# A change to a kernel

A Trainium2 kernel in Tile. Each change is traced through the code before it is run; then its result is given, and at the end why.

## The inputs

From the reference program:

~~~python
D_MODEL = 1024
BATCH = 1
SEQ = 2048
DEPTH = 1
DEC_BATCH = 8
DEC_SEQ = 4
PAST_LEN = 4096
PAGE_SIZE = 128
D_MIX = D_MODEL
N_HEADS_ATT = 8
HEAD_DIM = 64
D_ATT = N_HEADS_ATT * HEAD_DIM
N_GROUPS_SGU = 8
SGU_GROUP_DIM = 64
D_SGU = N_GROUPS_SGU * SGU_GROUP_DIM
CHUNK = 128
BRANCHES = ((128, 1), (512, 4), (2048, 16))
WINDOW = max(w for w, _ in BRANCHES)
Q_BLOCK = 128
N_BUCKETS = 32
MAX_DISTANCE = WINDOW
D_FF = -(-8 * D_MODEL // (3 * 256)) * 256
D_IN = 3 * D_ATT + 2 * D_SGU
EPS = 1e-6
NEG_INF = -1e30
kernel_name = "hymba_dilated_sgu_decoder_step"
_drawn_inputs = setup_inputs
def setup_inputs(seed: int = 0) -> dict:
    key = jax.random.key(seed)
    ks = jax.random.split(key, 20)
    wb = min(WINDOW, PAST_LEN)
    f32 = jnp.float32
    nrm = lambda k, shape: jax.random.normal(k, shape, dtype=f32)
    return {
        "x_prompt": nrm(ks[0], (BATCH, SEQ, D_MODEL)),
        "x_sample": nrm(ks[1], (DEC_BATCH, DEC_SEQ, D_MODEL)),
        "cache_k_win": nrm(ks[2], (DEPTH, DEC_BATCH, wb, N_HEADS_ATT, HEAD_DIM)),
        "cache_v_win": nrm(ks[3], (DEPTH, DEC_BATCH, wb, N_HEADS_ATT, HEAD_DIM)),
        "norm1_g": 1.0 + 0.02 * nrm(ks[4], (DEPTH, D_MODEL)),
        "w_in": nrm(ks[5], (DEPTH, D_MODEL, D_IN)) * D_MODEL ** -0.5,
        "sgu_ln_g": 1.0 + 0.02 * nrm(ks[6], (DEPTH, D_SGU)),
        "sgu_ln_b": 0.02 * nrm(ks[7], (DEPTH, D_SGU)),
        "sgu_w": nrm(ks[8], (DEPTH, N_GROUPS_SGU, CHUNK, CHUNK)) * CHUNK ** -0.5,
        "sgu_b": 1.0 + 0.02 * nrm(ks[9], (DEPTH, N_GROUPS_SGU, CHUNK)),
        "w_out": nrm(ks[10], (DEPTH, D_MIX, D_MODEL)) * D_MIX ** -0.5,
        "norm2_g": 1.0 + 0.02 * nrm(ks[11], (DEPTH, D_MODEL)),
        "w_gate": nrm(ks[12], (DEPTH, D_MODEL, D_FF)) * D_MODEL ** -0.5,
        "w_up": nrm(ks[13], (DEPTH, D_MODEL, D_FF)) * D_MODEL ** -0.5,
        "w_down": nrm(ks[14], (DEPTH, D_FF, D_MODEL)) * D_FF ** -0.5,
        "rel_bias": 0.5 * nrm(ks[15], (N_BUCKETS, N_HEADS_ATT)),
        "final_g": 1.0 + 0.02 * nrm(ks[16], (D_MODEL,)),
    }
def setup_inputs(seed=0):
    import zlib
    import numpy as np
    out = dict(_drawn_inputs(seed))
    spreads = {}
    factors = {'norm1_g': 2.871,
     'sgu_ln_g': 2.743,
     'sgu_ln_b': 2.849,
     'sgu_b': 4.716,
     'norm2_g': 4.571,
     'final_g': 2.854}
    for name, (base, spread) in spreads.items():
        noise = np.random.default_rng([zlib.crc32(name.encode()), seed]).standard_normal(out[name].shape)
        drawn = base * np.exp(spread * noise) if base else spread * noise
        out[name] = jnp.asarray(drawn.astype(out[name].dtype))
    for name, factor in factors.items():
        out[name] = (out[name] * factor).astype(out[name].dtype)
    return out
~~~

## The kernel

This version passes the check below. Parts that the changes do not touch are left out, as marked.

~~~python
import math
from contextlib import ExitStack
import numpy as np
import concourse.bass as bass
import concourse.tile as tile
from concourse import mybir
from concourse._compat import with_exitstack
from concourse.masks import make_identity
F32 = mybir.dt.float32
F32R = mybir.dt.float32r
AF = mybir.ActivationFunctionType
OP = mybir.AluOpType
# ... lines 13 to 16 left out
P = 128
T = 2048
NT = T // P
D = 1024
KD = D // P
H = 8
C = 64
DA = 512
# ... lines 25 to 27 left out
ST = 4
SR = SB * ST
# ... lines 30 to 40 left out
    def at(self, step, phase, fn, *args):
        self.events.append((step, self.PHASES.index(phase), self.n, fn, args))
        self.n += 1
# ... lines 44 to 49 left out
def hymba_step(ctx: ExitStack, tc: tile.TileContext, A: dict, O: dict):
    nc = tc.nc
    sync, act, dve, pool, pe = nc.sync, nc.scalar, nc.vector, nc.gpsimd, nc.tensor
    consts = ctx.enter_context(tc.tile_pool(name="consts", bufs=1))
# ... lines 54 to 56 left out
    turn = [0]
# ... lines 58 to 61 left out
    def ps_t(which=None):
        if which is None:
            which = turn[0]
            turn[0] ^= 1
        return psum.tile([P, 512], F32, name="ps_t%d" % which, tag="t%d" % which, bufs=1)
# ... lines 67 to 80 left out
    ident = consts.tile([P, P], F32, name="ident")
# ... lines 82 to 85 left out
    def small(tag, width, bufs, rows=P):
        return consts.tile([P, width], F32, name=tag, tag=tag, bufs=bufs)[:rows]
    def split_sb(hi, lo, src, eng_hi=None, eng_lo=None):
        if eng_hi is None:
            act.activation(hi, src, AF.Copy)
        else:
            eng_hi.tensor_copy(hi, src)
        (eng_lo or pool).tensor_sub(lo, src, hi.bitcast(F32))
# ... lines 94 to 102 left out
    def rstd_of(r, ss, n, rows, width):
        v = small("rs_v", width, 4, rows) if width == 1 else small("rs_vw", NT, 2, rows)[:, 0:width]
# ... lines 105 to 108 left out
    at = plan.at
# ... lines 110 to 115 left out
    def wide_tile(name):
        return rp.tile([P, 4, 512], F32R, name=name, tag="wide", bufs=2)
# ... lines 118 to 120 left out
    xp = left.enter_context(tc.tile_pool(name="xp", bufs=8))
    wp = left.enter_context(tc.tile_pool(name="wp", bufs=8))
    gate_stack = ExitStack()
    gp = gate_stack.enter_context(tc.tile_pool(name="gp", bufs=1, side="right"))
    sp = left.enter_context(tc.tile_pool(name="sp", bufs=1))
    def big_raw():
        return gp.tile([P, KD, P], F32, name="xr", tag="xr", bufs=2)
    def quad_tile():
        return gp.tile([P, 4, DA], F32, name="un", tag="un", bufs=2)
    xT = {}
    def x_load(t):
        xT[t, "r"] = r = big_raw()
        sync.dma_start(r, A["x_promptT"][:, t * P:(t + 1) * P].rearrange("(k p) t -> p k t", p=P))
    def x_split(t, eng_lo=None):
        xh = xp.tile([P, KD, P], F32R, name="xh", tag="xh")
        xl = xp.tile([P, KD, P], F32R, name="xl", tag="xl")
        split_sb(xh, xl, xT.pop((t, "r")), eng_lo=eng_lo)
        xT[t] = (xh, xl)
    ORDER = ("qkugv", "ugqkv")
    COL = {"q": 0, "k": DA, "v": 2 * DA, "u": 3 * DA, "g": 4 * DA}
    W = {}
    def w_load(n):
        half, ki, k = n // (5 * KD), n // KD % 5, n % KD
        c0 = COL[ORDER[half][ki]]
        W[n, "r"] = r = raw_tile()
        sync.dma_start(r, A["w_in"][k * P:(k + 1) * P, c0:c0 + 512])
    def w_split(n):
        r, k = W.pop((n, "r")), n % KD
        wh = wp.tile([P, 512], F32R, name="wh", tag="wh")
        wl = wp.tile([P, 512], F32R, name="wl", tag="wl")
        act.activation(wh, r, AF.Copy, scale=g1c[:, k:k + 1])
        dve.scalar_tensor_tensor(wl, r, g1c[:, k:k + 1], wh.bitcast(F32), op0=OP.mult, op1=OP.subtract)
        W[n] = (wh, wl)
    ss = gp.tile([P, NT], F32, name="ss")
    xn = {}
    def norm1_load(t):
        xn[t] = quad_tile()[:, 0:2]
        sync.dma_start(xn[t], A["x_prompt"][t * P:(t + 1) * P, :].rearrange("p (a b) -> p a b", a=2))
    def norm1_square(t):
        x = xn.pop(t)
# ... lines 161 to 167 left out
    lng = gp.tile([P, DA], F32, name="lng")
    lnb = gp.tile([P, DA], F32, name="lnb")
# ... lines 170 to 173 left out
    def gate_loads():
        mask["w"] = big_raw()
        sync.dma_start(mask["w"], A["sgu_wT"])
        mask["c"] = big_raw()[:, 0]
        sync.dma_start(mask["c"], A["causal"])
        sync.dma_start(sgb, A["sgu_bT"])
        sync.dma_start(lng, dap(A["sgu_ln_g"], 0, [[0, P], [1, DA]]))
        sync.dma_start(lnb, dap(A["sgu_ln_b"], 0, [[0, P], [1, DA]]))
        dve.memset(wbd, 0.0)
        sync.dma_start(sgbs, dap(A["sgu_bT"], 0, [[0, SB], [H, ST], [1, H]]))
        sync.dma_start(cms, A["causal_s"])
    def gate_diagonal(b):
        sync.dma_start(wbd[b * ST:(b + 1) * ST, :, b * ST:(b + 1) * ST], A["sgu_wT"][0:ST, :, 0:ST])
    def gate_masks():
        dve.tensor_mul(mask["w"], mask["w"], mask["c"].unsqueeze(1).broadcast_to([P, H, P]))
        split_sb(wg_h, wg_l, mask["w"])
        dve.tensor_mul(wbd, wbd, cms.unsqueeze(1).broadcast_to([SR, H, SR]))
    xs = consts.tile([P, KD, 2 * SR], F32R, name="xs", tag="cats").rearrange("p k (a b) -> p k a b", a=2)
    rstds = gp.tile([2 * SR, 2], F32, name="rstds")
    sss = gp.tile([2 * SR, 1], F32, name="sss")
    vns = gp.tile([SR, DA], F32, name="vns")
    def sample_load():
        mask["xn"] = quad_tile()[0:2 * SR, 0:2]
        for a in range(2):
            sync.dma_start(mask["xn"][a * SR:(a + 1) * SR], A["x_sample"].rearrange("p (a b) -> p a b", a=2))
        mask["xr"] = big_raw()[:, 0:2].rearrange("p a (b t) -> p (a b) t", t=SR)
        sync.dma_start(mask["xr"], A["x_sampleT"].rearrange("(k p) t -> p k t", p=P))
    def sample_split():
        act.activation(mask["xn"], mask["xn"], AF.Square, accum_out=sss)
        rstd_of(rstds[:, 0:1], sss, D, 2 * SR, 1)
        dve.tensor_scalar(rstds[:, 1:2], rstds[:, 0:1], 0.125, None, op0=OP.mult)
        act.activation(xs[:, :, 0, :], mask["xr"], AF.Copy)
# ... lines 206 to 213 stand in the diff
                o.append(ps_o())
            outs[half, ki, gi] = o
# ... lines 216 to 221 stand in the diff
            pe.matmul(o[j], xl[:, k, :], wh, start=False, stop=(k == KD - 1))
        if len(GROUPS[gi]) == 2 and half == 0:
            for z, w_ in enumerate((wh, wl)):
                pe.matmul(o[2][0:2 * SR, :], xs[:, k].rearrange("p a b -> p (a b)"), w_, start=(k == 0 and z == 0),
                          stop=(k == KD - 1 and z == 1))
    zn = {}
    def scaled(key, ps, t):
        zn[key, t] = z = zn_tile()
        act.activation(z, ps, AF.Copy, scale=(rstdn if key == "q" else rstd)[:, t:t + 1])
    def transposed(which, key, t):
        z = zn[key, t]
        pt = ps_t(0)
        for j in range(4):
            pe.transpose(pt[:, j * P:(j + 1) * P], z[:, j * P:(j + 1) * P], ident)
        thl = zn[which, t] = pair_tile()
        act.activation(thl[:, 0], pt, AF.Copy)
        dve.tensor_sub(thl[:, 1], pt, thl[:, 0].bitcast(F32))
    def store_transposed(which, t):
        thl = zn.pop((which, t)).rearrange("p z (a t) -> p z a t", a=4)
# ... lines 241 to 244 left out
    def value_split(t):
        z = zn["v", t].rearrange("p (h c) -> p h c", h=H)
        vv = zn["vv", t] = pair_tile().rearrange("p z t -> p (z t)").rearrange("p (h z c) -> p h z c", h=H, z=2)
        split_sb(vv[:, :, 0, :], vv[:, :, 1, :], z, eng_hi=dve)
    def store_values(t):
        sync.dma_start(v_d[t * P:(t + 1) * P], zn.pop(("vv", t)).bitcast(F32))
    def layer_norm_a(src, rows):
        st = small("bn", 6, 2, rows)
        mv = small("mv", 2, 3, rows)
        dve.bn_stats(st, src)
        dve.bn_aggr(mv, st)
        v = small("ln_v", 1, 3, rows)
        r = small("ln_r", 1, 3, rows)
# ... lines 258 to 260 left out
    def layer_norm_b(src, rows, mv, v, r):
        newton(r, v)
        dve.scalar_tensor_tensor(src, src, mv[:, 0:1], lng[:rows], op0=OP.subtract, op1=OP.mult)
        act.activation(src, src, AF.Copy, scale=r)
# ... lines 265 to 267 left out
    def gate_norm_b(t):
        layer_norm_b(zn["g", t], P, *zn.pop(("ln", t)))
    def gate_split(t):
        if t % 4 == 0:
            vn[t // 4] = (wide_tile("vnh"), wide_tile("vnl"))
        vh, vl = vn[t // 4]
        split_sb(vh[:, t % 4], vl[:, t % 4], zn.pop(("g", t)))
    def scaled_u(ps, t):
        if t % 4 == 0:
            un[t // 4] = quad_tile()
        act.activation(un[t // 4][:, t % 4], ps, AF.Copy, scale=rstd[:, t:t + 1])
    def gates(g, g2):
        pt = ps_t(0)
        vh, vl = vn[g]
        for e in range(2):
            gg = g2 * 2 + e
            pg = pt[:, e * 256:(e + 1) * 256].rearrange("p (n c) -> p n c", n=4)
            for i, (w_, v_) in enumerate(((wg_h, vh), (wg_h, vl), (wg_l, vh))):
                pe.matmul(pg, w_[:, gg, :], v_[:, :, gg * C:(gg + 1) * C], start=(i == 0), stop=(i == 2))
        for e in range(2):
            gg = g2 * 2 + e
            u = un[g].rearrange("p n (g c) -> p n g c", g=H)[:, :, gg, :]
            dve.scalar_tensor_tensor(u, pt[:, e * 256:(e + 1) * 256].rearrange("p (n c) -> p n c", n=4),
                                     sgb[:, gg:gg + 1], u, op0=OP.add, op1=OP.mult)
    def gated(g, ct):
        zn["so", g, ct] = so = gp.tile([P, 512], F32, name="so", tag="so", bufs=2)
        pt = ps_t(0)
        for n in range(4):
            pe.transpose(pt[:, n * P:(n + 1) * P], un[g][:, n, ct * P:(ct + 1) * P], ident)
        act.activation(so, pt, AF.Copy)
    def store_gated(g, ct):
        sync.dma_start(cat_d[DA + ct * P:DA + (ct + 1) * P, g * 512:(g + 1) * 512], zn.pop(("so", g, ct)))
    def sample_rows(kind, ps):
# ... lines 301 to 306 left out
        act.activation(t_, ps[SR:2 * SR, :], AF.Copy, scale=sc[SR:2 * SR])
# ... lines 308 to 311 left out
    def sample_store(kind):
        z = zn["s", kind]
        sync.dma_start(zs_d["qkv".index(kind)], z)
        if kind != "q":
            sync.dma_start(dap(O[kind + "s"], (WB - ST) * DA, [[WB * DA, SB], [DA, ST], [1, DA]]), z)
# ... lines 317 to 320 left out
    def sample_gate():
        z = zn["s", "g"]
        sync.dma_start(O["sv"], z)
        pg = ps_t(0)
        for gg in range(H):
            cs = slice(gg * C, (gg + 1) * C)
            pe.matmul(pg[0:SR, cs], wbd[:, gg, :], z[:, cs], start=True, stop=True)
        for gg in range(H):
            cs = slice(gg * C, (gg + 1) * C)
            dve.scalar_tensor_tensor(vns[:, cs], pg[0:SR, cs], sgbs[:, gg:gg + 1], vns[:, cs], op0=OP.add, op1=OP.mult)
        sync.dma_start(cs_d[:, DA:D], vns)
    rb = gp.tile([33, H], F32, name="rb")
    bias_s = gp.tile([P, 3, 1, ST * H], F32, name="bias_s")
    tb = {}
    def table_loads():
        dve.memset(rb, 1.0)
        sync.dma_start(rb[0:32, :], A["rel_bias"])
        tb["12"] = big_raw().rearrange("p a b -> p (a b)")
        sync.dma_start(tb["12"][0:33, 0:768], A["oh12"])
        sync.dma_start(tb["12"][0:33, 768:1024], A["oh3"])
    def table(c0, n, dst):
        pt = ps_t(0)
        pe.matmul(pt[0:H, 0:n], rb, tb["12"][0:33, c0:c0 + n], start=True, stop=True)
        l_ = zn_tile()[0:H, 0:n]
        act.activation(l_, pt[0:H, 0:n], AF.Copy, scale=-1.0)
# ... lines 346 to 349 left out
    def sample_table_load():
        tb["s"] = [big_raw().rearrange("p (a b) t -> p a b t", a=2)[0:33] for _ in range(2)]
        for a in range(3):
            sync.dma_start(tb["s"][a // 2][:, a % 2], A["ohs"][:, a * ST:(a + 1) * ST, :])
    def sample_table():
        pt = ps_t(0)
        for a in range(3):
            for t in range(ST):
                i = a * ST + t
                pe.matmul(pt[:, i * H:(i + 1) * H], tb["s"][a // 2][:, a % 2, t, :], rb, start=True, stop=True)
# ... lines 360 to 367 stand in the diff
        if u == 2 and zi == 1:
            x = sp.tile([P, DA], F32, name="kn", tag="kn", bufs=2)
        else:
            x = sp.tile([P, DA], F32, name="kv", tag="kv", bufs=4)
        base = b * WB * DA
        if u == 0:
            n = NFAR + ST
            sync.dma_start(x[0:NFAR], dap(src, base + t * DA, [[16 * DA, NFAR], [1, DA]]))
            act.dma_start(x[NFAR:n], dap(src, base + 1920 * DA, [[DA, ST], [1, DA]]))
        elif u == 1:
            n = NMID
            sync.dma_start(x[0:n], dap(src, base + (1536 + t) * DA, [[4 * DA, n], [1, DA]]))
        else:
            n = P
            sync.dma_start(x[0:P - ST], dap(src, base + 1924 * DA, [[DA, P - ST], [1, DA]]))
# ... lines 383 to 394 stand in the diff
        pr, n = unit.pop(("pr", b, t, u))
# ... lines 396 to 404 stand in the diff
        pt = ps_t(0)
        for u in range(3):
            pe.transpose(pt[:, u * P:(u + 1) * P], S[:, u, bg * 4:bg * 4 + 4, :].rearrange("p b t -> p (b t)"), ident)
        nm = small("nm", 3, 2)
        pp = S[:, :, bg * 4:bg * 4 + 4, :].rearrange("p u b t -> p u (b t)")
        dve.tensor_reduce(nm[:, 0:1], pt[:, 0:3 * P], axis=AX.X, op=OP.max)
        dve.tensor_scalar(nm[:, 1:2], nm[:, 0:1], -1.0, None, op0=OP.mult)
        act.activation(pp, pt[:, 0:3 * P].rearrange("p (u t) -> p u t", u=3), AF.Exp, bias=nm[:, 1:2], accum_out=nm[:, 2:3])
        unit["p", bg] = (pp, nm)
    def softmax_b(bg):
        pp, nm = unit["p", bg]
        dve.reciprocal(nm[:, 2:3], nm[:, 2:3])
        dve.tensor_scalar(pp, pp, nm[:, 2:3], None, op0=OP.mult)
    def softmax_c(bg):
        pp, _ = unit.pop(("p", bg))
        pt = ps_t(0)
        for u in range(3):
            pe.transpose(pt[:, u * P:(u + 1) * P], pp[:, u], ident)
        unit["pT", bg] = pT = sp.tile([P, 3, 4, ST, H], F32, name="pT", tag="pT", bufs=1)
        act.activation(pT.rearrange("p u b t h -> p (u b t h)"), pt[:, 0:3 * P], AF.Copy)
# ... lines 425 to 430 stand in the diff
            dve.tensor_copy(hi, pT[:, u, bi])
            dve.tensor_sub(lo, pT[:, u, bi], hi.bitcast(F32))
    def near_probabilities(b):
        pT = unit["pT", b // 4]
        bi = b % 4
        unit["z1"] = z1 = sp.tile([P, 2, ST * H], F32R, name="z1", tag="z1", bufs=1)
        src = pT[:, 2, bi].rearrange("p t h -> p (t h)")
        dve.tensor_copy(z1[:, 0, :], src)
# ... lines 439 to 446 stand in the diff
        vh, vl, n = unit.pop(("vs", b, i))
# ... lines 448 to 459 stand in the diff
        unit["ao"] = ao = zn_tile()[0:ST]
        act.activation(ao, pa[0:ST, :], AF.Copy)
# ... lines 462 to 477 stand in the diff
    for t in range(3, 8):
        at(2 * t - 6, "misc", x_load, t)
        at(2 * t - 4, "out", x_split, t)
    for j in range(8):
        s0 = 105 + 4 * j if j < 3 else 117 + 3 * (j - 3) if j < 6 else 127 + 3 * (j - 6)
        at(s0 - 3, "misc", x_load, 8 + j)
        at(s0, "out", x_split, 8 + j, dve if j % 2 else pool)
    n1 = [(0, 2), (1, 3), (3, 5), (5, 7), (7, 9), (9, 11), (11, 13), (13, 15)] + [(17 + 2 * i, 19 + 2 * i) for i in range(8)]
    for t, (a, b) in enumerate(n1):
        at(a, "misc", norm1_load, t)
        at(b, "out", norm1_square, t)
    for s0, a, b in ((6, 0, 3), (12, 3, 6), (16, 6, 8), (36, 8, 16)):
        at(s0, "early", norm1_scale, a, b)
    at(13, "misc", sample_load)
    at(15, "out", sample_split)
    at(32, "misc", gate_loads)
    for b in range(SB):
        at(34 + b, "misc", gate_diagonal, b)
    at(44, "out", gate_masks)
    at(46, "misc", table_loads)
    at(50, "turn", table, 0, 512, l12_d[:, 0:512])
    at(51, "turn", table, 512, 256, l12_d[:, 512:768])
    at(52, "turn", table, 768, 256, l3_d)
    at(55, "misc", table_spread)
    at(55, "misc", sample_table_load)
    at(59, "turn", sample_table)
    for half in range(2):
        for ki, kind in enumerate(ORDER[half]):
# ... lines 506 to 512 stand in the diff
                for j, tj in enumerate(tiles):
                    t = half * 8 + tj
                    e = e0 + (0 if last else 2 * j)
                    ps = lambda key=key, j=j: outs[key][j]
                    if kind == "u":
                        at(e, "out", lambda ps=ps, t=t: scaled_u(ps(), t))
                        continue
                    at(e, "early" if last else "out", lambda ps=ps, t=t, kind=kind: scaled(kind, ps(), t))
                    if kind in "qk":
                        which = "qk".index(kind)
                        at(e + 1, "turn", transposed, which, kind, t)
                        if kind == "k":
                            at(e + 1, "store", store_rows, kind, t)
                        at(e + 2, "store", store_transposed, which, t)
                    elif kind == "v":
                        at(e + 1, "turn", value_split, t)
                        at(e + 1, "store", store_rows, kind, t)
                        at(e + 2, "store", store_values, t)
                    else:
                        at(e + 1, "turn", gate_norm_a, t)
                        at(e + 2, "turn", gate_norm_b, t)
                        f = e + 4 + (3 if tj in (4, 5) else 0)
                        at(f, "turn", gate_split, t)
                        if tj % 4 == 3:
                            g = t // 4
                            for x in range(4):
                                at(f + 1 + x, "turn", gates, g, x)
                            for x in range(4):
                                at(f + 5 + x, "turn", gated, g, x)
                                at(f + 5 + x + 1, "store", store_gated, g, x)
                if half == 0 and gi == 2:
                    at(e0 + 6, "out", lambda key=key, kind=kind: sample_rows(kind, outs[key][2]))
                    if kind in "qkv":
                        at(e0 + 7, "store", sample_store, kind)
                    elif kind == "g":
                        at(e0 + 6, "out", sample_norm_a)
                        at(e0 + 7, "out", sample_norm_b)
                        at(e0 + 9, "turn", sample_gate)
    at(50, "misc", sample_start)
    key_units = [(b, t, u) for b in range(SB) for t in range(ST) for u in range(3)]
    key_steps = [60 + int(i / 1.5) for i in range(18)] + [72 + int(i / 0.85) for i in range(24)] + [101 + int(i / 1.15) for i in range(54)]
    for i, (b, t, u) in enumerate(key_units):
        s0 = key_steps[i]
        if u == 0:
            if t == 0:
# ... lines 558 to 580 stand in the diff
        at(s0 + 10, "store", sample_out_c, b)
    plan.run(190)
    gate_stack.close()
    hev_stack = ExitStack()
    hev = hev_stack.enter_context(tc.tile_pool(name="hev", bufs=1, side="right", reuse_waits="tile"))
    B0 = 240
    def hsmall(tag, width, bufs, rows=P):
        return hev.tile([P, width], F32, name=tag, tag=tag, bufs=bufs)[:rows]
    heads, loads, sts, fs = {}, {}, {}, {}
    def value_tile(n):
        if n % 3 == 1:
            return hev.tile([P, NT, 2 * C], F32R, name="ve", tag="v", bufs=1)
        return hv.tile([P, NT, 2 * C], F32R, name="v", tag="v", bufs=2)
    def load_head(h):
        d = heads[h] = {}
        rows = slice(h * C, (h + 1) * C)
        qk = hev if h % 2 == 0 else hod
        for nm, w_, parts in (("qh", 0, (0, 0)), ("k", 1, (0, 1)), ("ql", 0, (1, 1))):
            t_ = d[nm] = qk.tile([P, T], F32R, name=nm, tag="qk", bufs=3)
            for s in range(2):
                sync.dma_start(t_[s * C:(s + 1) * C, :].bitcast(F32), qk_d[w_, parts[s], rows, :])
# ... lines 602 to 607 left out
        if h == 0:
            t_ = d["vb"] = value_tile(2 * h + 1)
            for n0, n1 in ((0, 10), (10, NT)):
                sync.dma_start(t_[:, n0:n1].bitcast(F32), dap(v_d, n0 * P * H * 2 * C, [[H * 2 * C, P], [P * H * 2 * C, n1 - n0], [1, 2 * C]]))
                yield
        t_ = d["vp"] = value_tile(2 * h)
        sync.dma_start(t_.bitcast(F32), dap(v_d, h * 2 * C, [[NT * H * 2 * C, P], [H * 2 * C, NT], [1, 2 * C]]))
        yield
        if h > 0:
            t_ = d["vb"] = value_tile(2 * h + 1)
            sync.dma_start(t_.bitcast(F32), dap(v_d, h * 2 * C, [[H * 2 * C, P], [P * H * 2 * C, NT], [1, 2 * C]]))
            yield
    def band_scores(it):
# ... lines 621 to 625 left out
        n1 = 3 if nk == 5 else nk
        c0 = 512 - n1 * P
        segs = [(c0, 512, k0 * P)]
        if nk > n1:
            segs.append((512, 512 + (nk - n1) * P, (k0 + n1) * P))
        qs = slice(n * P, (n + 1) * P)
# ... lines 632 to 637 left out
        it.update(e=e, k0=k0, nk=nk, w=w)
# ... lines 639 to 642 left out
    def band_turn(it):
# ... lines 644 to 650 left out
        for a in range(0, nk, 3):
            m = min(3, nk - a)
            pt = ps_t()
            for i in range(m):
                c0 = (a + m - 1 - i) * P
                pe.transpose(pt[:, i * P:(i + 1) * P], e[:, c0:c0 + P], ident)
            p3 = pt[:, 0:m * P].rearrange("p (a b) -> p a b", a=m)
            s0 = (4 - (i0 + a + m - 1) + j) * 4 + j
            hh = grp["ph"][:, s0:s0 + 4 * (m - 1) + 1:4, :]
            act.activation(hh, p3, AF.Copy)
            it["lo"].append((grp["pl"][:, s0:s0 + 4 * (m - 1) + 1:4, :], p3, hh))
# ... lines 662 to 664 left out
    def band_values(it, part):
# ... lines 666 to 670 left out
        L = len(order)
# ... lines 672 to 678 left out
    def band_out(it):
        ob = ap_.tile([P, 512], F32, name="ob", tag="ob", bufs=2)
        act.activation(ob, it["grp"]["o"], AF.Copy)
        it["ob"] = ob
    def band_store(it):
        G, h, ob = it["n"] // 4, it["h"], it["ob"]
        sync.dma_start(dap(o_d, h * C * T + G * 512, [[DA * T, 2], [T, C], [1, 512]]), ob)
    def strided_scores(it):
# ... lines 687 to 689 left out
        for a in range(4):
            qs = bass.ds(r4 * 4 + a, P, step=NT)
# ... lines 692 to 704 left out
    def strided_turn(it):
        pt = ps_t()
# ... lines 707 to 711 left out
        it.update(eh=eh, el=el, lo=[(el, pt, eh)])
# ... lines 713 to 731 left out
    def stats(st):
        pt = ps_t()
# ... lines 734 to 739 left out
    def stats_load(h):
        s12[h] = hsmall("s12", 2 * NT, 2).rearrange("p (a t) -> p a t", a=2)
        sync.dma_start(s12[h], dap(st_d, h * 2 * T, [[NT, P], [T, 2], [1, NT]]))
    def weights_a(h, st):
        f = hsmall("f", 3 * NT, 2).rearrange("p (a t) -> p a t", a=3)
# ... lines 745 to 749 left out
    def weights_b(h, st, f):
        m = f[:, 2, :]
        dd = hsmall("dd", 2 * NT, 2).rearrange("p (a t) -> p a t", a=2)
# ... lines 753 to 756 left out
        dve.tensor_mul(f[:, 0:2, :], f[:, 0:2, :], m.unsqueeze(1).broadcast_to([P, 2, NT]))
    def weights_store(h, f):
        sync.dma_start(dap(f_d, h * 2 * T, [[NT, P], [T, 2], [1, NT]]), f[:, 0:2, :])
# ... lines 760 to 762 left out
    def merge_load(mg, h, t0, tiles):
        x, ff = mg[t0] = tiles()
        w, row = x.shape[-1], h * C
        sync.dma_start(x, dap(o_d, row * T + t0, [[T, P], [DA * T, 4], [1, w]]))
        for e in range(2):
            sync.dma_start(ff[e * C:(e + 1) * C], dap(f_d, (h + e) * 2 * T + t0, [[0, C], [T, 2], [1, w]]))
# ... lines 769 to 775 left out
    def merge_store(mg, h, t0):
        x = mg.pop(t0)[0][:, 0, :]
        sync.dma_start(cat_d[h * C:h * C + P, t0:t0 + x.shape[-1]], x)
    sgu = {}
    def sgu_weight(half, k):
        if k == 0:
            sgu["w"] = (wide_tile("swh"), wide_tile("swl"))
        sgu["r", k] = raw_tile()
        sync.dma_start(sgu["r", k], A["w_out"][DA + k * P:DA + (k + 1) * P, half * 512:(half + 1) * 512])
    def sgu_weight_split(k):
        split_sb(sgu["w"][0][:, k, :], sgu["w"][1][:, k, :], sgu.pop(("r", k)))
    def sgu_load(u, queue=sync):
        tt = u % NT
        sgu["r", u] = r = raw_tile()
        queue.dma_start(r.rearrange("p (k t) -> p k t", k=4), cat_d[DA:D, tt * P:(tt + 1) * P].rearrange("(k p) t -> p k t", p=P))
    def sgu_split(u, eng):
        r = sgu.pop(("r", u))
        c = pair_tile()
        split_sb(c[:, 0], c[:, 1], r, eng_hi=eng, eng_lo=eng or dve)
        c = c.rearrange("p z (k t) -> p z k t", k=4)
        sgu[u] = dict(ch=c[:, 0], cl=c[:, 1])
    def sgu_load_x(u, queue=sync):
        half, tt = u // NT, u % NT
        sgu["x", u] = x = zn_tile()
        queue.dma_start(x, A["x_prompt"][tt * P:(tt + 1) * P, half * 512:(half + 1) * 512])
# ... lines 801 to 808 left out
    def sgu_out(u):
        x = sgu["x", u]
        dve.tensor_add(x, x, sgu.pop(u)["o"])
    def sgu_store(u):
        half, tt = u // NT, u % NT
        sync.dma_start(x1_d[tt * P:(tt + 1) * P, half * 512:(half + 1) * 512], sgu.pop(("x", u)))
    cats = consts.tile([P, KD, 2 * SR], F32R, name="cats", tag="cats")
# ... lines 816 to 818 left out
    def sgu_sample_cat():
        c = sgu.pop("c")
        pt = ps_t()
        for a in range(2):
            for k in range(4):
                pe.transpose(pt[:, (a * 4 + k) * SR:(a * 4 + k + 1) * SR], c[:, a, k * P:(k + 1) * P], ident[0:SR, 0:SR])
        pt3 = pt[:, 0:KD * SR].rearrange("p (k t) -> p k t", k=KD)
        act.activation(cats[:, :, 0:SR], pt3, AF.Copy)
        dve.tensor_sub(cats[:, :, SR:2 * SR], pt3, cats[:, :, 0:SR].bitcast(F32))
    def sgu_sample_load(half):
        sgu["sx"] = zn_tile()[0:SR]
        sync.dma_start(sgu["sx"], A["x_sample"][:, half * 512:(half + 1) * 512])
    def sgu_sample():
        ps = sgu["sp"] = ps_t()
# ... lines 833 to 836 left out
    def sgu_sample_out():
        x, ps = sgu["sx"], sgu["sp"]
        tmp = zn_tile()[0:SR]
        act.activation(tmp, ps[SR:2 * SR], AF.Copy)
# ... lines 841 to 844 left out
    def begin(h):
        loads[h] = load_head(h)
        sts[h] = dict(t=hsmall("st", 4 * NT, 3).rearrange("p (a t) -> p a t", a=4))
    def load(h):
        next(loads[h])
    def scores(it):
        it.update(d=heads[it["h"]], st=sts[it["h"]]["t"])
        (strided_scores if it["kind"] == "s" else band_scores)(it)
    items = []
    for h in range(H):
        grp, grp_s = {}, {}
        part_s = [dict(kind="s", h=h, n=r4, grp=grp_s) for r4 in range(4)]
        part_b = []
        for n in range(NT):
# ... lines 859 to 865 stand in the diff
        at((222, 222, 224, 224, 226, 226, 228)[y], "misc", load, 0)
    at(232, "misc", load, 0)
    for y in range(2):
        at(B0 + 3, "early", load, 0)
    for i, it in enumerate(items):
        x, h, n = B0 + i, it["h"], it["n"]
        at(x, "scores", scores, it)
        if it["kind"] == "s":
            at(x + 1, "exp", strided_exp, it)
            at(x + 3, "turn", strided_turn, it)
            at(x + 4, "low", low_parts, it)
            at(x + 4, "values", strided_values, it)
            at(x + 5, "out", strided_out, it)
            if n == 3:
                at(x + 6, "out", strided_store, it)
            continue
        at(x + 1, "exp", band_exp, it)
        at(x + 2, "turn", band_turn, it)
        at(x + 3, "low", low_parts, it)
# ... lines 885 to 891 stand in the diff
            for y in range(9):
                at(x + y, "misc", load, h + 1)
        if n == NT - 1:
            end = h == H - 1
            y = x + 3 if end else x + 4
            at(x + 3, "scores" if end else "misc", lambda h=h: stats(sts[h]))
            at(y, "misc", lambda h=h: stats_store(h, sts[h]))
            at(y + 2, "misc", stats_load, h)
# ... lines 900 to 906 left out
                    at(x + 14 + 4 * ch, "misc", merge_load, mg, h - 1, ch * MC, merge_tiles)
                    at(x + 17 + 4 * ch, "misc", merge, mg, ch * MC, pool)
                    at(x + 20 + 4 * ch, "misc", merge_store, mg, h - 1, ch * MC)
    for k in range(4):
        at(226 + 2 * k, "misc", sgu_weight, 0, k)
        at(229 + 2 * k, "out", sgu_weight_split, k)
    at(B0 + 19, "misc", sgu_sample_cat_load)
    at(B0 + 22, "scores", sgu_sample_cat)
    at(B0 + 22, "misc", sgu_sample_load, 0)
    at(B0 + 24, "scores", sgu_sample)
# ... lines 917 to 923 stand in the diff
                at(x0 + 8 + k, "misc", sgu_weight, 1, k)
                at(x0 + 10 + k, "out", sgu_weight_split, k)
            x1 = [B0 + i for i, it in enumerate(items) if it["n"] == NT - 1][5]
            at(x1 + 6, "misc", sgu_sample_load, 1)
            at(x1 + 8, "scores", sgu_sample)
            at(x1 + 9, "scores", sgu_sample_out)
            at(x1 + 11, "out", sgu_sample_store, 1)
        if u < len(spots):
            x0 = spots[u]
            at(x0, "misc", sgu_load, u)
            at(x0 + 2, "out", sgu_split, u, pool)
            at(x0 + 2, "misc", sgu_load_x, u)
            for part, y in enumerate((5, 6, 6, 7)):
                at(x0 + y, "values", sgu_part, u, part)
            at(x0 + 8, "out", sgu_out, u)
            at(x0 + 9, "out", sgu_store, u)
        else:
            x0 = L + 6 + u - len(spots)
            at(x0 - 3, "misc", sgu_load, u, act)
            at(x0 - 1, "scores", sgu_split, u, None)
            at(x0 - 1, "misc", sgu_load_x, u, act)
            for part in range(4):
                at(x0, "values", sgu_part, u, part)
            at(x0, "out", sgu_out, u)
            at(x0 + 1, "early", sgu_store, u)
    plan.run(B0)
# ... lines 950 to 960 left out
    fc = left.enter_context(tc.tile_pool(name="fc", bufs=1, reuse_waits="tile"))
    TB = 8 * P + SR
# ... lines 963 to 967 left out
    pieces = [(src, dst, b, q) for src, dst in (("cache_k", "ks"), ("cache_v", "vs")) for b in range(SB) for q in range(8)]
    def roll(n):
        for src, dst, b, q in pieces[:n]:
            r0, r1 = q * 256, min((q + 1) * 256, WB - ST)
            sync.dma_start(O[dst][b, r0:r1, :], A[src][b, ST + r0:ST + r1, :])
        del pieces[:n]
# ... lines 974 to 978 left out
    def tick():
        clock[0] += 1
        while due and min(due)[0] <= clock[0]:
            fn, args = due.pop(min(due))
            fn(*args)
    gate, raws, wd = {}, {}, {}
    def load_gate(f):
        fs = slice(f * P, (f + 1) * P)
        for i, src in enumerate((A["w_gate"], A["w_up"])):
            raws["g", f, i] = w_ = fraw()
            sync.dma_start(w_.rearrange("p (k c) -> p k c", k=KD), src[:, fs].rearrange("(k p) c -> p k c", p=P))
            roll(1)
    def split_gate(f):
        gate[f] = []
        for i in range(2):
            wh, wl = gate_tiles()
            split_sb(wh, wl, raws.pop(("g", f, i)))
            gate[f].append((wh, wl))
    def load_down(f):
        raws["d", f] = w_ = fraw()
        sync.dma_start(w_, A["w_down"][f * P:(f + 1) * P, :])
        roll(1)
    def split_down(f):
        dh = fl.tile([P, 1024], F32R, name="dh", tag="dh", bufs=2)
        dl = fl.tile([P, 1024], F32R, name="dl", tag="dl", bufs=2)
        split_sb(dh, dl, raws.pop(("d", f)), eng_hi=dve)
        wd[f % FC] = (dh, dl)
    class Block:
        def __init__(self, b0, b1):
            self.b0, self.nt = b0, b1 - b0
            self.last = b1 == NT
# ... lines 1010 to 1020 left out
    def load_wo(B, half, k2):
        B.raw[half, k2] = w_ = fraw()
        sync.dma_start(w_.rearrange("p (a c) -> p a c", a=2),
                       A["w_out"][k2 * 2 * P:(k2 + 1) * 2 * P, half * 512:(half + 1) * 512].rearrange("(a p) c -> p a c", p=P))
    def split_wo(B, half, k2, tiles, eng_lo):
        wh, wl = tiles
        split_sb(wh, wl, B.raw.pop((half, k2)), eng_lo=eng_lo)
# ... lines 1028 to 1036 left out
    def split_cat(B, i, nk=4, eng_lo=None, between=False):
        if between:
            c = fc.tile([P, KD, TB], F32R, name="cx", tag="xh2").rearrange("p a b -> p (a b)")
# ... lines 1040 to 1043 left out
        split_sb(ch[:, :, 0:nk], cl[:, :, 0:nk], B.raw.pop(i)[:, :, 0:nk], eng_lo=eng_lo)
# ... lines 1045 to 1048 left out
    def out_unit(B, i, half, ks=range(4)):
        tick()
        hs = slice(half * 512, (half + 1) * 512)
        ps = ps_o()
        for k in ks:
            first, last = k == ks[0], k == ks[-1]
# ... lines 1055 to 1072 left out
    def rms_a(B, i):
        n = B.rows[i]
        xn = fx.tile([P, D], F32, name="xn2", tag="xn2", bufs=2)
        s1 = fl.tile([P, 3], F32, name="s1", tag="s1", bufs=4)
# ... lines 1077 to 1085 left out
    def norm2_a(B, i):
        n = B.rows[i]
        xn, s1 = rms_a(B, i)
# ... lines 1089 to 1095 left out
    def norm2_c(B, i, xn):
        n = B.rows[i]
        for kk in range(2):
            pt = ps_t()
# ... lines 1100 to 1106 left out
    def gate_unit(B, f, a, b):
# ... lines 1108 to 1111 left out
        for q_, (wh, wl) in enumerate(((gh, gl), (uh, ul))):
            for k in range(KD):
                if k % 4 == 0:
                    tick()
                ks = slice(k * P, (k + 1) * P)
# ... lines 1117 to 1129 left out
        for half in range(2):
# ... lines 1131 to 1144 left out
    def final_a(B, i):
# ... lines 1146 to 1152 left out
        s1 = fl.tile([P, 3], F32, name="s1", tag="s1", bufs=4)
# ... lines 1154 to 1178 left out
        for half in range(2):
# ... lines 1180 to 1200 left out
    for s, e, half, k2, eng in ((0, 2, 0, 0, dve), (0, 2, 0, 1, pool), (2, 4, 1, 0, dve), (4, 6, 1, 1, pool)):
# ... lines 1202 to 1217 left out
    for i, half, ks, n in units:
# ... lines 1219 to 1224 left out
    fl = right.enter_context(tc.tile_pool(name="fl", bufs=1, side="right", reuse_waits="tile"))
# ... lines 1226 to 1229 left out
    B.xh = fc.tile([P, KD, TB], F32R, name="xh2", tag="xh2")
    B.xl = fc.tile([P, KD, TB], F32R, name="xl2", tag="xl2")
# ... lines 1232 to 1236 left out
    for bi, B in enumerate(blocks):
        if bi:
            B.xh = fc.tile([P, KD, TB], F32R, name="xh2", tag="xh2")
            B.xl = fc.tile([P, KD, TB], F32R, name="xl2", tag="xl2")
# ... lines 1241 to 1341 left out
def _shape_constants():
# ... lines 1343 to 1359 left out
    headmask = np.repeat((rr[:, None] % H == np.arange(H)[None, :]).astype(np.float32), C, axis=1)
    sel = ((rr[:, None] % SR) // H == np.arange(ST)[None, :]).astype(np.float32)
# ... lines 1362 to 1390 left out
def kernel(**inputs):
# ... lines 1392 to 1394 left out
    arrays, A, O = {}, {}, {}
    for name, a in _arrays(inputs).items():
        arrays[f"in_{name}_dram"] = a
        A[name] = nc.dram_tensor(f"in_{name}_dram", a.shape, mybir.dt.from_np(a.dtype), kind="ExternalInput").ap()
    for name, shape in _OUT.items():
        O[name] = nc.dram_tensor(f"out_{name}_dram", shape, F32, kind="ExternalOutput").ap()
# ... lines 1401 to 1407 left out
~~~

## The check

Each version is built for the chip and then run in the instruction-level simulator with its race detector on. The run must end, and the outputs must be finite and agree with the reference within bounds. A version can fail by a data race, a semaphore race, a deadlock, NaN or inf, wrong values, a read of memory that it has not written, or a refusal by the build. The simulator fills memory that was never written with NaN and refuses most reads of bytes that still belong to an earlier tile. Tile gives a tile its slot at its first write; tiles of one tag take their slots in the order in which the code first writes them, while other ready work may be reordered; a deadlock over slots is found when the kernel is built.

## Change 1, to the kernel above

~~~diff
--- before.py
+++ after.py
@@ -206,8 +206,8 @@
         dve.tensor_sub(xs[:, :, 1, :], mask["xr"], xs[:, :, 0, :].bitcast(F32))
     GROUPS = ((0, 1, 2), (3, 4, 5), (6, 7))
     un, vn, outs = {}, {}, {}
-    def products(half, ki, gi, k):
-        if k == 0:
+    def products(half, ki, gi, k, only=None):
+        if k == 0 and not only:
             s = ps_s()
             o = [s[:, 0], s[:, 1]]
             if len(GROUPS[gi]) == 3 or half == 0:
@@ -216,6 +216,8 @@
         o = outs[half, ki, gi]
         wh, wl = W[(half * 5 + ki) * KD + k]
         for j, t in enumerate(GROUPS[gi]):
+            if only not in (None, j):
+                continue
             xh, xl = xT[half * 8 + t]
             pe.matmul(o[j], xh[:, k, :], wh, start=(k == 0), stop=False)
             pe.matmul(o[j], xh[:, k, :], wl, start=False, stop=False)
@@ -360,8 +362,6 @@
         dve.tensor_copy(bias_s.rearrange("p a b c -> p (a b c)"), pt[:, 0:96])
     NFAR, NMID = 96, 96
     S = sp.tile([P, 3, SB, ST * H], F32, name="S_s")
-    z0 = sp.tile([P, 2, ST, 2, ST, H], F32R, name="z0")
-    hm = sp.tile([2 * SR, H, C], F32, name="hm")
     sel = sp.tile([2 * SR, ST], F32, name="sel")
     unit = {}
     def unit_load(key, src, zi, u, b, t):
@@ -383,12 +383,12 @@
             sync.dma_start(x[P - ST:P], zs_d[zi, b * ST:(b + 1) * ST, :])
         unit[key] = (x, n)
     def query_load(b, t):
-        unit["q", b, t] = q = sp.tile([P, DA], F32, name="qb", tag="qv", bufs=2)
+        unit["q", b, t] = q = sp.tile([P, DA], F32, name="qb", tag="qv", bufs=3)
         act.dma_start(q, dap(zs_d, (b * ST + t) * DA, [[0, P], [1, DA]]))
     def key_unit(b, t, u, eng):
         x, n = unit["k", b, 2] if u == 2 else unit.pop(("k", b, t, u))
         q = unit["q", b, t]
-        pr = sp.tile([P, DA], F32, name="pr", tag="pr", bufs=2)
+        pr = sp.tile([P, DA], F32, name="pr", tag="pr", bufs=3)
         eng.tensor_mul(pr[0:n], x[0:n], q[0:n])
         unit["pr", b, t, u] = (pr, n)
     def key_sum(b, t, u):
@@ -396,9 +396,12 @@
         dve.reduce_sum(S[0:n, u, b, t * H:(t + 1) * H], pr[0:n].rearrange("p (h c) -> p h c", h=H), axis=AX.X)
     def sample_start():
         dve.memset(S, 0.0)
+        sync.dma_start(sel, A["sel"])
+    def values_start():
+        unit["z0"] = z0 = sp.tile([P, 2, ST, 2, ST, H], F32R, name="z0", tag="kn", bufs=2)
         dve.memset(z0.bitcast(F32), 0.0)
-        sync.dma_start(hm.rearrange("p h c -> p (h c)"), A["headmask"])
-        sync.dma_start(sel, A["sel"])
+        unit["hm"] = sp.tile([P, DA], F32, name="hm", tag="kn", bufs=2)[0:2 * SR]
+        sync.dma_start(unit["hm"], A["headmask"])
     def sample_bias():
         dve.tensor_add(S, S, bias_s.broadcast_to([P, 3, SB, ST * H]))
     def softmax_a(bg):
@@ -425,6 +428,7 @@
     def probabilities(b):
         pT = unit["pT", b // 4]
         bi = b % 4
+        z0 = unit["z0"]
         for u in range(2):
             hi = bass.AP(tensor=z0.tensor, offset=z0.offset + u * ST * 2 * SR, ap=[list(z0.ap[0]), [2 * SR + H, ST], [1, H]])
             lo = bass.AP(tensor=z0.tensor, offset=z0.offset + u * ST * 2 * SR + SR, ap=[list(z0.ap[0]), [2 * SR + H, ST], [1, H]])
@@ -439,8 +443,8 @@
         dve.tensor_sub(z1[:, 1, :], src, z1[:, 0, :].bitcast(F32))
     def value_unit_split(b, i, u, t):
         x, n = unit.pop(("v", b, i))
-        vh = sp.tile([P, DA], F32R, name="vh", tag="qv", bufs=2)
-        vl = sp.tile([P, DA], F32R, name="vl", tag="pr", bufs=2)
+        vh = sp.tile([P, DA], F32R, name="vh", tag="qv", bufs=3)
+        vl = sp.tile([P, DA], F32R, name="vl", tag="pr", bufs=3)
         split_sb(vh[0:n], vl[0:n], x[0:n], eng_lo=pool if i % 2 else dve)
         unit["vs", b, i] = (vh, vl, n)
     def value_unit(b, i, u, t):
@@ -448,12 +452,12 @@
         if i == 0:
             unit["po"] = ps_t(1)
         po = unit["po"]
-        lt = unit["z1"].rearrange("p l t -> p (l t)") if u == 2 else z0[:, u, t].rearrange("p l t h -> p (l t h)")
+        lt = unit["z1"].rearrange("p l t -> p (l t)") if u == 2 else unit["z0"][:, u, t].rearrange("p l t h -> p (l t h)")
         pe.matmul(po[0:2 * SR], lt[0:n], vh[0:n], start=(i == 0), stop=False)
         pe.matmul(po[0:2 * SR], lt[0:n], vl[0:n], start=False, stop=(i == 8))
     def sample_out_a():
-        unit["om"] = om = sp.tile([P, DA], F32, name="om", tag="pr", bufs=2)[0:2 * SR]
-        dve.tensor_mul(om, unit["po"][0:2 * SR], hm.rearrange("p h c -> p (h c)"))
+        unit["om"] = om = sp.tile([P, DA], F32, name="om", tag="pr", bufs=3)[0:2 * SR]
+        dve.tensor_mul(om, unit["po"][0:2 * SR], unit["hm"])
     def sample_out_b():
         unit["pa"] = pa = ps_t(0)
         pe.matmul(pa[0:ST, :], sel, unit["om"], start=True, stop=True)
@@ -462,16 +466,25 @@
     def sample_out_c(b):
         sync.dma_start(cs_d[b * ST:(b + 1) * ST, 0:DA], unit["ao"])
     sync.dma_start(g1c, A["norm1_c"])
-    w_load(0)
-    x_load(0)
-    w_split(0)
-    x_split(0, dve)
-    for t in (1, 2):
-        x_load(t)
-        w_load(t)
-        x_split(t, dve)
-        w_split(t)
-    for n in range(3, 2 * 5 * KD):
+    def x_half(t, z):
+        if z == 0:
+            xT[t, "r"] = big_raw()
+            xT[t] = (xp.tile([P, KD, P], F32R, name="xh", tag="xh"), xp.tile([P, KD, P], F32R, name="xl", tag="xl"))
+        ks = slice(z * 4, z * 4 + 4)
+        sync.dma_start(xT[t, "r"][:, ks], A["x_promptT"][z * 512:(z + 1) * 512, t * P:(t + 1) * P].rearrange("(k p) t -> p k t", p=P))
+    def x_half_split(t, z):
+        ks = slice(z * 4, z * 4 + 4)
+        xh, xl = xT[t]
+        split_sb(xh[:, ks], xl[:, ks], xT[t, "r"][:, ks], eng_lo=dve)
+    first = [("w", 0), ("x", 0, 0), ("w", 1), ("w", 2), ("w", 3), ("x", 1, 0), ("x", 2, 0), ("w", 4), ("x", 0, 1), ("w", 5), ("x", 1, 1),
+             ("w", 6), ("x", 2, 1), ("w", 7)]
+    for n, v in enumerate(first + [None, None]):
+        if v:
+            (w_load if v[0] == "w" else x_half)(*v[1:])
+        if n >= 2:
+            v = first[n - 2]
+            (w_split if v[0] == "w" else x_half_split)(*v[1:])
+    for n in range(KD, 2 * 5 * KD):
         need = n // KD * 24 + n % KD
         at(max(need - 7, -1), "misc", w_load, n)
         at(max(need - 4, -1), "out" if need > 4 else "misc", w_split, n)
@@ -506,7 +519,12 @@
             for gi, tiles in enumerate(GROUPS):
                 start = ((half * 5 + ki) * 3 + gi) * 8
                 for k in range(KD):
-                    at(start + k, "values", products, half, ki, gi, k)
+                    if start == 0:
+                        for j in range(3):
+                            n = 3 * k + j
+                            at(k, "values", products, half, ki, gi, n // 12 * 4 + n % 4, n % 12 // 4)
+                    else:
+                        at(start + k, "values", products, half, ki, gi, k)
                 e0 = start + 8
                 last = e0 == 240
                 key = (half, ki, gi)
@@ -558,23 +576,24 @@
                 at(s0 - 2, "misc", unit_load, ("k", b, 2), A["cache_k"], 1, 2, b, 0)
             at(s0 - 2, "misc", query_load, b, t)
         if u < 2:
-            at(s0 - 2, "misc", unit_load, ("k", b, t, u), A["cache_k"], 1, u, b, t)
-        at(s0, "out", key_unit, b, t, u, pool if i < 66 and u > 0 else dve)
+            at(s0 - 3, "misc", unit_load, ("k", b, t, u), A["cache_k"], 1, u, b, t)
+        at(s0, "out", key_unit, b, t, u, pool if u == 1 or u == 2 and not 18 <= i < 42 else dve)
         at(s0 + 1, "out", key_sum, b, t, u)
     at(151, "early", sample_bias)
+    at(151, "out", values_start)
     V0 = 160
     for bg in range(2):
-        s0 = V0 - 8 + bg * 36
+        s0 = V0 - 8 + bg * 33
         at(s0, "turn", softmax_a, bg)
         at(s0 + 2, "early", softmax_b, bg)
-        at(s0 + 3, "turn", softmax_c, bg)
+        at(s0 + (5 if bg else 3), "turn", softmax_c, bg)
     for b in range(SB):
         s0 = V0 + 19 * b // 2
         at(s0 - 3, "misc", near_probabilities, b)
         at(s0, "early", probabilities, b)
         for i, (u, t) in enumerate([(2, 0)] + [(u, t) for u in range(2) for t in range(ST)]):
             at(s0 + i - 3, "misc", unit_load, ("v", b, i), A["cache_v"], 2, u, b, t)
-            at(s0 + i - 1, "out", value_unit_split, b, i, u, t)
+            at(s0 + i - 2, "out", value_unit_split, b, i, u, t)
             at(s0 + i, "out", value_unit, b, i, u, t)
         at(s0 + 9, "early", sample_out_a)
         at(s0 + 9, "out", sample_out_b)
@@ -859,7 +878,7 @@
             if n % 4 == 0:
                 grp = {}
             part_b.append(dict(kind="b", h=h, n=n, grp=grp))
-        items += part_s + part_b if h else part_b[0:4] + part_s + part_b[4:]
+        items += part_s + part_b if h else part_b[0:8] + part_s + part_b[8:]
     L = B0 + len(items) - 1
     at(222, "misc", begin, 0)
     for y in range(7):
@@ -885,7 +904,7 @@
         if n % 4 == 3:
             for part in range(3):
                 at(x + 3 + part, "values", band_values, it, part)
-            at(x + 6, "early" if n == NT - 1 or (h == 0 and n == 3) else "mid", band_out, it)
+            at(x + 6, "early" if n == NT - 1 or (h == 0 and n == 7) else "mid", band_out, it)
             at(x + 7, "early", band_store, it)
         if n == 2 and h < H - 1:
             at(x, "misc", begin, h + 1)
@@ -917,7 +936,7 @@
     at(B0 + 25, "scores", sgu_sample_out)
     at(B0 + 27, "misc", sgu_sample_store, 0)
     spots = [B0 + i for i, it in enumerate(items) if it["kind"] == "b" and it["n"] in (3, 7, 11)]
-    del spots[NT + 1], spots[0]
+    del spots[NT + 1], spots[1]
     for u in range(2 * NT):
         if u == NT:
             for k in range(4):
~~~

### Trace

1. Hunks in order.
   - `products` gains `only`: accumulators `outs[...]`, PE order.
   - `z0` and `hm` lose their private `sp` buffers.
   - Tags `qv` and `pr` go from 2 to 3 slots (`qb`, `vh`, `pr`, `vl`, `om`).
   - `values_start` creates `z0` and `hm` under tag `kn`; readers move to `unit["z0"]` and `unit["hm"]`.
   - The start is rewritten: `x_half`, `x_half_split` and list `first`, touching `xr`, `xh`, `xl`, raw tiles, `wh`, `wl`.
   - Group 0 products get a new (k, j) order.
   - Key loads come one step earlier, key multiplies change engine, the second softmax moves, and value splits come one step earlier.
   - Head 0 items run 8 bands, then 4 strided, then 8 bands; `spots[1]` is deleted instead of `spots[0]`.

2. `products`, start 0. With `n = 3 * k + j`, k is `n // 12 * 4 + n % 4` and `only` is `n % 12 // 4`. n=0..3 gives k 0..3, only 0; n=4..7 k 0..3, only 1; n=8..11 only 2; n=12 gives k 4, only 0; n=23 gives k 7, only 2. All 24 pairs occur once. Allocation runs under `if k == 0 and not only`: true at n=0 (only 0), false at n=4 and n=8, true for `None`. No second allocation replaces the accumulators.

3. Each j gets `start=(k == 0)` once, before its other k, and `stop` at k=7. Could one j's start wipe another's sum? The Trainium skill on PSUM says a start clears bits of the whole 2 KiB bank it writes. Each `o[j]` is 512 fp32 columns wide, a full bank, so the three are in separate banks. The last product is at step 7 and the readers at e0=8. Closed.

4. Start loads. `x_half(t, 0)` makes the tiles and loads k 0..3; `x_half(t, 1)` loads rows 512..1023 into k 4..7. Destination and source are both [128, 4, 128]. The splits cover both halves, and list `first` holds ("x", t, 0) and ("x", t, 1) for t 0, 1, 2 and ("w", 0..7). The two `None` entries flush the last two splits. All `xh` and `wh` bytes read by group 0 have a writer. The plan continues at `range(KD, ...)`, so no weight is loaded twice or missed; `wh` has 8 slots for weights 0..7, and weight 8 (split at step 20) follows weight 0's last product at step 16.

5. Slots of `xr`: `bufs=2`. The order is x(0,0) at position 1, x(1,0) at 5, x(2,0) at 6, x(0,1) at 8, x(1,1) at 10, x(2,1) at 12. Tile t=2 is first written while t=0 and t=1 still await their second halves. Does this lock up? The write of t=2 needs t=0 released, meaning after the DMA x(0,1) and its split on ScalarE and VectorE. Those come later in code, on the same `sync` engine for the DMA.

6. Following that wait: x(0,1) writes a tile that already has its slot and has no input but DRAM. Its split writes `xh`/`xl` of t=0, tag with 8 slots, also already placed. Nothing in it depends on t=2. First writes within tag `xr` stay 0, 1, 2. Other ready work may be moved ahead, so x(0,1) and its split can precede x(2,0), after which the slot is free. There is no dependency cycle; among the loads, only strict code order on `sync` would make one. The weights between use another tag, and their splits need neither x tile. The cost is a later x(2,0). It remains the riskiest point.

7. Space. `qv` and `pr` add 2 x 2048 B. `z0` was 2·4·2·4·8 = 512 words, 2048 B; `hm` was 8·64 words, 2048 B. The net is zero, and both fit a 2048 B `kn` slot.

8. Tag `kn`. Its other users are `u == 2 and zi == 1`: eight key tiles, one per b. The last key unit is at 101 + int(53/1.15) = 147. `values_start` is at 151, so `z0` and `hm` get the slots of b=6 and b=7 after their `key_unit` reads. No later `kn` tile is made, since value loads have zi=2 and go to `kv`. `z0` is memset whole; `hm` is written on rows 0..63 and read on those rows in `sample_out_a`. First reads are step 160 (`probabilities`) and 169. Names exist before use. Closed.

9. Loads at s0−3, tag `kv`, 4 slots. At 1.5 units a step, steps 60, 62 hold u=0,1 and 61, 63 hold u=2: a four-step window has 4 tiles. At 1.15 units a step a window has at most 5 units, of which 4 have u<2. Fits. Early loads read only the cache. The multiplies moved to `pool` have SBUF operands only.

10. Value tiles. At step s the `out` order runs `value_unit(i-2)` before `value_unit_split(i)`, by event number. So two or three `vh` live. At s0+9 `early`, `pr` holds at most vl(0'), vl(1') of the next b and `om`: three. `sample_out_b` and value_unit(0') precede split 2' by number. Load at s0+i−3 precedes split at s0+i−2. Closed.

11. Softmax for bg 1: a at 185, b at 187, c at 190. `pT` has one slot; its last old reader is `probabilities(3)` at 160+28 = 188, before 190. `near_probabilities(4)` is at 195, after. `z0` is rewritten at the next s0 (≥ s0+9), after value unit 8 at s0+8. Closed.

12. Item order. Head 0's n=7 is at B0+7, strided items at B0+8..11, n=11 still at B0+15. `band_out` for n=7 is `early` at B0+13, one step after the first strided values at B0+12: the same distance as formerly for n=3 (B0+9, B0+8), and the `early` condition moved along. The spot at n=3 runs its parts at B0+8..10 and out at B0+11, before those strided values. The bodies that take the PSUM tiles are left out.

13. Head 1's second value tile (n=3, tag `v` in `hv`, 2 slots) waits for head 0's `vp` (n=0), whose strided reads now end at B0+15 instead of B0+11. Is that circular? Strided values need `vp` of head 0, loaded at B0+3 at the latest, and not head 1's tile. It is a delay only; head 1's scores begin at B0+20. `del spots[NT + 1], spots[1]` removes 17 first, so the length and later indices stay.

14. Weighing. Accumulation, initialisation, names and space close on printed lines. The riskiest new access is x(2,0) taking an `xr` slot as the third tile before x(0,1) is written; it closes because x(0,1) depends on nothing after it and may be issued first. The left-out PSUM lines for items leave a little doubt. The forecast is a pass.

Verdict before the run: it passes the check (chance of passing: 77 in 100).

### Result

The version deadlocked.

~~~text
DeadlockException: Deadlock detected!
Tile xr_150 (needed by I-153, InstDMACopy from kernel.py::474) is waiting for a slot of tag 'xr' (without tag= or offset=, a tile's tag is its name) of pool 'gp' (bufs=2); all of that tag's slots are held by xr_122, xr_142.
If the tiles on a line above must be live at the same time, raise bufs= for their tag or give some of them another tag.
  line 1420, in kernel: with tile.TileContext(nc) as tc:
~~~

## Trying a fix

Steps 5 and 6 name this wait but close it wrongly: xr_150 is x(2,0), held out by xr_122 (t=0) and xr_142 (t=1) under `bufs=2`. Its write in `first` precedes x(0,1), and scheduling did not move x(0,1) ahead. The repair must therefore put x(0,1) and its split earlier in code order.

~~~diff
--- before.py
+++ after.py
@@ -477,5 +477,5 @@
         xh, xl = xT[t]
         split_sb(xh[:, ks], xl[:, ks], xT[t, "r"][:, ks], eng_lo=dve)
-    first = [("w", 0), ("x", 0, 0), ("w", 1), ("w", 2), ("w", 3), ("x", 1, 0), ("x", 2, 0), ("w", 4), ("x", 0, 1), ("w", 5), ("x", 1, 1),
+    first = [("w", 0), ("x", 0, 0), ("w", 1), ("w", 2), ("w", 3), ("x", 1, 0), ("x", 0, 1), ("w", 4), ("w", 5), ("x", 2, 0), ("x", 1, 1),
              ("w", 6), ("x", 2, 1), ("w", 7)]
     for n, v in enumerate(first + [None, None]):
~~~

x(0,1) is entry 6, so the lag of two emits its split at n=8, before x(2,0) at n=9. The t=0 slot is then free without later work, and no space is added. Each load still occurs once, and `w` loads never run longer than the former three in a row. A hidden fault remains possible in the new item order, where head 1's value tile waits longer for head 0; its PSUM lines are left out. Chance of passing: 80 in 100.

The patched version passed the check.

The pass confirms that two `xr` slots suffice once x(0,1) and its split precede x(2,0); the patched version was not run on a chip. The patch cures the fault, giving up the issue of x(2,0) ahead of `("w", 4)` and `("w", 5)`. "The repair must therefore put" is too strong: the message also offers more `bufs` or another tag. Whether moving the load alone would do was not tested.

## Why change 1 failed

The rule that decides the case is that a tile keeps its slot until its last user, later parts included, and, where the engines keep the written order, a first write that needs the slot cannot count on those parts being moved ahead of it. The first half comes from the message, which lists both holders as still held; the second is what the deadlock shows, though the message does not say why x(0,1) stayed behind.

Before the change, `x_load(0)` filled a whole block and `x_split(0, dve)` read all of it before `x_load(2)` came in code, so the slot's last user was always earlier.

On a chip. The build stops while the instructions are being ordered, so no program exists and nothing reaches a chip.

The trace in hindsight. Step 6 went wrong. Step 5 only raised the question, so "close it wrongly" in the section on the fix fits step 6 alone. Step 6 wrote that "x(0,1) and its split can precede x(2,0)", and step 14 rested the pass on it. Permission to reorder was taken as a promise that a later DMA would be moved past a blocked one. Step 6 itself said "only strict code order on `sync` would make one", and left that condition open.

It also did not run the split lag: `v = first[n - 2]` places the split of `("x", 2, 0)` before that of `("x", 0, 1)`, so in code order ScalarE and VectorE meet the blocked tile first as well. Steps 7, 8 and 11 hold as recounted: the equal 4096 bytes, step 147 for the last key unit, and steps 185, 187 and 190 for the softmax.

To carry over. When a load is split into parts that share one tile, count at each first write, in code order, that tile and the earlier tiles of its tag whose last use on any engine has not yet come. If they exceed `bufs` and the engines keep the written order, do not rest a pass on the scheduler moving a later part ahead.
